# A change to a kernel

A Trainium2 kernel in raw Bass. Each change is traced through the code before it is run; then its result is given, and at the end why.

## The inputs

From the reference program:

~~~python
D_MODEL = 2048
BATCH = 1
SEQ = 512
DEPTH = 1
GLA_HEADS = 4
GLA_DK = D_MODEL // 16
GLA_DV = D_MODEL // 8
GLA_KEY_WIDTH = GLA_HEADS * GLA_DK
GLA_VAL_WIDTH = GLA_HEADS * GLA_DV
GLA_GATE_RANK = 16
GLA_TAU = 16.0
GLA_CHUNK = 64
CONV_WIDTH = D_MODEL // 2
CONV_KERNEL = 31
MIX_WIDTH = GLA_VAL_WIDTH + CONV_WIDTH
IN_WIDTH = 2 * GLA_KEY_WIDTH + 2 * GLA_VAL_WIDTH + GLA_GATE_RANK + 2 * CONV_WIDTH
SPLIT_Q = GLA_KEY_WIDTH
SPLIT_K = 2 * GLA_KEY_WIDTH
SPLIT_V = 2 * GLA_KEY_WIDTH + GLA_VAL_WIDTH
SPLIT_R = 2 * GLA_KEY_WIDTH + 2 * GLA_VAL_WIDTH
SPLIT_A = 2 * GLA_KEY_WIDTH + 2 * GLA_VAL_WIDTH + GLA_GATE_RANK
PEER_HEADS = 8
PEER_NKEYS = 128
PEER_EXPERTS = PEER_NKEYS * PEER_NKEYS
PEER_QDIM = 256
PEER_TOPK = 16
PEER_BLOCK = 128
LN_EPS = 1e-5
DEEPNORM_ALPHA = (2.0 * DEPTH) ** 0.25
DEEPNORM_BETA = (8.0 * DEPTH) ** -0.25
kernel_name = "hymba_gla_conformer_peer_deepnorm"
_drawn_inputs = setup_inputs
def setup_inputs(seed: int = 0) -> dict:
    key = jax.random.key(seed)
    ks = jax.random.split(key, 20)
    def nrm(k, shape, scale):
        return jax.random.normal(k, shape, jnp.float32) * scale
    return {
        "x": nrm(ks[0], (BATCH, SEQ, D_MODEL), 1.0),
        "w_in": nrm(ks[1], (DEPTH, D_MODEL, IN_WIDTH), D_MODEL ** -0.5),
        "w_a2": nrm(ks[2], (DEPTH, GLA_GATE_RANK, GLA_KEY_WIDTH), GLA_GATE_RANK ** -0.5),
        "b_a": nrm(ks[3], (DEPTH, GLA_KEY_WIDTH), 0.1),
        "gla_norm_g": 1.0 + nrm(ks[4], (DEPTH, GLA_VAL_WIDTH), 0.02),
        "conv_w": nrm(ks[5], (DEPTH, CONV_KERNEL, CONV_WIDTH), CONV_KERNEL ** -0.5),
        "conv_b": nrm(ks[6], (DEPTH, CONV_WIDTH), 0.02),
        "conv_ln_g": 1.0 + nrm(ks[7], (DEPTH, CONV_WIDTH), 0.02),
        "conv_ln_b": nrm(ks[8], (DEPTH, CONV_WIDTH), 0.02),
        "w_out": nrm(ks[9], (DEPTH, MIX_WIDTH, D_MODEL), DEEPNORM_BETA * MIX_WIDTH ** -0.5),
        "ln1_g": 1.0 + nrm(ks[10], (DEPTH, D_MODEL), 0.02),
        "ln1_b": nrm(ks[11], (DEPTH, D_MODEL), 0.02),
        "w_q": nrm(ks[12], (DEPTH, D_MODEL, PEER_HEADS * PEER_QDIM), D_MODEL ** -0.5),
        "sub_k1": nrm(ks[13], (DEPTH, PEER_HEADS, PEER_NKEYS, PEER_QDIM // 2), (PEER_QDIM // 2) ** -0.5),
        "sub_k2": nrm(ks[14], (DEPTH, PEER_HEADS, PEER_NKEYS, PEER_QDIM // 2), (PEER_QDIM // 2) ** -0.5),
        "u_tab": nrm(ks[15], (DEPTH, PEER_EXPERTS, D_MODEL), D_MODEL ** -0.5),
        "v_tab": nrm(ks[16], (DEPTH, PEER_EXPERTS, D_MODEL), DEEPNORM_BETA),
        "ln2_g": 1.0 + nrm(ks[17], (DEPTH, D_MODEL), 0.02),
        "ln2_b": nrm(ks[18], (DEPTH, D_MODEL), 0.02),
    }
def setup_inputs(seed=0):
    import zlib
    import numpy as np
    out = dict(_drawn_inputs(seed))
    spreads = {}
    factors = {'gla_norm_g': 3.402,
     'conv_ln_g': 2.992,
     'conv_ln_b': 3.311,
     'ln2_g': 2.824,
     'ln2_b': 2.842}
    for name, (base, spread) in spreads.items():
        noise = np.random.default_rng([zlib.crc32(name.encode()), seed]).standard_normal(out[name].shape)
        drawn = base * np.exp(spread * noise) if base else spread * noise
        out[name] = __import__('jax').numpy.asarray(drawn.astype(out[name].dtype))
    for name, factor in factors.items():
        out[name] = (out[name] * factor).astype(out[name].dtype)
    return out
~~~

## The kernel

This version passes the check below. Parts that the changes do not touch are left out, as marked.

~~~python
from contextlib import ExitStack
import numpy as np
import concourse.bass as bass
from concourse import mybir
from concourse.alu_op_type import AluOpType as ALU
F32 = mybir.dt.float32
F32R = mybir.dt.float32r
U32 = mybir.dt.uint32
I32 = mybir.dt.int32
ACT = mybir.ActivationFunctionType
AX = mybir.AxisListType
P = 128
T = 512
D = 2048
KT = D // P
TB = T // P
CHUNK = 1024
HALF = CHUNK // P
HEADS = 4
DV = 256
GC = 64
NGC = T // GC
TAPS = 31
CT = 8
PH = 8
NK = 128
TOPK = 16
NRAW = 4
NSPLIT = 2
GRP = 8
NGRP = NK // GRP
TILES_IN = 1 + 10 * HEADS
TILES_OUT = KT
TILES_Q = 2 * PH
C_IN = 2 * TILES_IN
C_OUT = 2 * TILES_OUT
C_Q = 2 * TILES_Q
C_HEAD = C_IN + C_OUT + C_Q
C_GRP = 4 * GRP
C_ALL = C_HEAD + NGRP * C_GRP
TG = 64
NTG = T // TG
EPS = 1e-5
ALPHA = 2.0 ** 0.25
TAU = 16.0
LOWEST = -3.0e38
def build(nc, stream, xT, w_a2, b_a, conv_w, vecs_conv, gla_g, ln_vecs, sub_k, out):
    es = ExitStack()
    with es:
        def sem(name):
            return es.enter_context(nc.semaphore(name))
        def sb(name, shape, dt=F32, ctx=es):
            return ctx.enter_context(nc.sbuf_tensor(name, shape, dt))
        xhi = sb("xhi", [P, KT, T], F32R)
        xlo = sb("xlo", [P, KT, T], F32R)
        raw = sb("raw", [P, NRAW, CHUNK])
        whi = sb("whi", [P, NSPLIT, CHUNK], F32R)
        wlo = sb("wlo", [P, NSPLIT, CHUNK], F32R)
        ident = sb("ident", [P, P])
        iota = sb("iota", [P, P])
        lnv = sb("lnv", [P, 4, KT])
        subk = sb("subk", [P, TILES_Q, NK])
        keyT = sb("keyT", [P, 3, T])
        mean_of = sb("mean_of", [P, 3, P])
        rstd = sb("rstd", [P, T])
        eps_col = sb("eps_col", [P, 1])
        front = ExitStack()
        def fb(name, shape, dt=F32):
            return sb(name, shape, dt, front)
# ... lines 70 to 100 left out
        lsq = sb("lsq", [P, 2, T], F32, mid)
        hful = sb("hful", [P, 2, T], F32, mid)
        mid.close()
        ret = ExitStack()
        def rb(name, shape, dt=F32):
            return sb(name, shape, dt, ret)
        score = rb("score", [P, TILES_Q, TB, NK])
# ... lines 108 to 117 left out
        best = rb("best", [P, TB, PH * TOPK])
        pick = rb("pick", [P, PH * TOPK, TOPK])
        keyf = rb("keyf", [P, 3, TB, PH * TOPK])
        gsum = rb("gsum", [P, TB * PH, 1])
        gexp = rb("gexp", [P, TB, PH * TOPK])
        ret.close()
        gat = ExitStack()
        gstage = sb("gstage", [P, 2, NK, TG], F32, gat)
        hotL = sb("hotL", [P, 2, 4, P], F32, gat)
        hotR = sb("hotR", [P, 2, 4, P], F32, gat)
        gat.close()
        pee = ExitStack()
        acc = sb("acc", [P, KT, T], F32, pee)
        shi = sb("shi", [P, GRP, T], F32R, pee)
        slo = sb("slo", [P, GRP, T], F32R, pee)
        gtile = sb("gtile", [P, 4, T], F32, pee)
        act_u = sb("act_u", [P, 2, T], F32, pee)
        s_f = sb("s_f", [P, 2, T], F32, pee)
        ysq = sb("ysq", [P, 2, T], F32, pee)
        pee.close()
        ps = es.enter_context(nc.psum_tensor("ps", [P, 8, T], F32))
        gates = nc.dram_tensor("gates", (NTG, P, NK, TG), F32, kind="Internal").ap()
        raw_landed = [sem(f"raw_landed{s}") for s in range(NRAW)]
        hi_made, lo_made = sem("hi_made"), sem("lo_made")
        split_begun = sem("split_begun")
        chunk_used = sem("chunk_used")
# ... lines 144 to 170 left out
        act_turn = sem("act_turn")
        sc_sub, sc_exp = sem("sc_sub"), sem("sc_exp")
        keys_made, keys_turned, keys_copied = sem("keys_made"), sem("keys_turned"), sem("keys_copied")
        hots_made, g_done, g_copied = sem("hots_made"), sem("g_done"), sem("g_copied")
        gstored = [sem("gstored0"), sem("gstored1")]
        g_landed = [sem(f"g_landed{i}") for i in range(4)]
        acc_ready = sem("acc_ready")
        u_act, s_prod, s_hi, s_lo = sem("u_act"), sem("s_prod"), sem("s_hi"), sem("s_lo")
        part_done, part_read = sem("part_done"), sem("part_read")
        y_sum, y_store, y_out = sem("y_sum"), sem("y_store"), sem("y_out")
        out_stored = sem("out_stored")
        BA, GG, CB, CG, CBB = 0, HEADS, 3 * HEADS, 3 * HEADS + CT, 3 * HEADS + 2 * CT
        HQ, HK, HV0, HV1, HG0, HC0, HG1, HC1, HR0, HR1 = range(10)
        def kv_of(n):
            return ps[:, 2 + 2 * (n % 2) + n // 4, (n // 2 % 2) * DV:(n // 2 % 2 + 1) * DV]
        def tile_of(h, which):
            return 1 + 10 * h + which
        block = es.enter_context(nc.Block())
        @block.sync
        def _(sp):
            for i in range(4):
                half = conv_out if i < 2 else gla_out
                sp.dma_start(half[:, 4 * (i % 2):4 * (i % 2) + 4, :], xT[:, 4 * i:4 * i + 4, :]).then_inc(x_landed[i], 16)
            for c in range(NRAW):
                sp.dma_start(raw[:, c, :], stream[c]).then_inc(raw_landed[c], 16)
            body = stream[NRAW:NRAW + (C_HEAD - NRAW) // NRAW * NRAW].rearrange("(i s) p f -> i s p f", s=NRAW)
            with sp.Fori(0, (C_HEAD - NRAW) // NRAW) as i:
                for s in range(NRAW):
                    sp.wait_ge(lo_made, NRAW * i + s + 1)
                    sp.dma_start(raw[:, s, :], body[i, s]).then_inc(raw_landed[s], 16)
            done = NRAW + (C_HEAD - NRAW) // NRAW * NRAW
            for c in range(done, C_HEAD):
                sp.wait_ge(lo_made, c - NRAW + 1)
                sp.dma_start(raw[:, c % NRAW, :], stream[c]).then_inc(raw_landed[c % NRAW], 16)
            table = stream[C_HEAD:C_ALL].rearrange("(g h s) p f -> g h s p f", g=NGRP, s=2 * NRAW)
            gview = gates.rearrange("n p (g i e) t -> g i e p n t", g=NGRP, e=4)
            def load(g, i, s, gates_too):
                slot = (C_HEAD + s) % NRAW
                sp.wait_ge(lo_made, C_GRP * g + 2 * NRAW * i + (C_HEAD - NRAW + s + 1))
                sp.dma_start(raw[:, slot, :], table[g, i, s]).then_inc(raw_landed[slot], 16)
                if gates_too and s % 2 == 0:
                    e = s // 2
                    sp.wait_ge(s_prod, GRP * g + 4 * i + (e + 1))
                    sp.dma_start(gtile[:, e, :].rearrange("p (n t) -> p n t", t=TG), gview[g, i, e]).then_inc(g_landed[e], 16)
            for half in range(2):
                sp.wait_ge(gstored[half], 16 * NTG // 2)
            with sp.Fori(0, NGRP) as g:
                with sp.Fori(0, GRP // 4) as i:
                    for s in range(2 * NRAW):
                        load(g, i, s, True)
                with sp.Fori(GRP // 4, GRP // 2) as i:
                    for s in range(2 * NRAW):
                        load(g, i, s, False)
            for i in range(4):
                sp.wait_ge(y_out, 4 * i + 4)
                sp.dma_start(out[:, 4 * i:4 * i + 4, :], acc[:, 4 * i:4 * i + 4, :]).then_inc(out_stored, 16)
            sp.wait_ge(out_stored, 64)
        @block.gpsimd
        def _(pool):
            pool.memset(ident[:, :], 0.0)
            pool.memset(causal[:, :, :], 1.0)
            pool.memset(reset[:, :], 1.0)
            pool.memset(eps_col[:, :], EPS)
            pool.memset(mean_of[:, 0, :], 1.0 / DV)
            pool.memset(mean_of[:, 1, :], 1.0 / (CT * P))
            pool.memset(mean_of[:, 2, :], 1.0 / D)
            pool.iota(iota[:, :], pattern=[[1, P]], base=0, channel_multiplier=0,
                      allow_small_or_imprecise_dtypes=True).then_inc(consts, 1)
            pool.wait_ge(consts, 1)
            pool.affine_select(out=ident[:, :], in_=ident[:, :], compare_op=ALU.not_equal, fill=1.0, base=0,
                               pattern=[[-1, P]], channel_multiplier=1)
            pool.memset(reset[:, :].rearrange("p (n c) -> p n c", c=GC)[:, :, 0:1], 0.0)
            pool.affine_select(out=causal[:, :, :], in_=causal[:, :, :], compare_op=ALU.is_ge, fill=0.0,
                               base=0, pattern=[[0, TB], [1, P]], channel_multiplier=-1).then_inc(consts, 1)
            pool.wait_ge(consts, 2)
            pool.memset(causal[0:GC, :, GC:P], 0.0).then_inc(consts, 1)
            pool.wait_ge(consts, 3)
            def split(slot, k, landed, c1):
                pool.wait_ge(chunk_used, c1)
                pool.wait_ge(raw_landed[slot], landed)
                pool.sem_inc(split_begun, 1)
                pool.tensor_scalar(whi[:, k, :], raw[:, slot, :], 1.0, 0.0, ALU.mult, ALU.add).then_inc(hi_made, 1)
                pool.wait_ge(hi_made, c1)
                pool.sem_inc(split_begun, 1)
                pool.tensor_tensor(wlo[:, k, :], raw[:, slot, :], whi[:, k, :].bitcast(F32),
                                   ALU.subtract).then_inc(lo_made, 1)
            total = C_ALL
            with pool.Fori(0, total // NRAW) as i:
                for s in range(NRAW):
                    split(s, s % NSPLIT, 16 * i + 16, NRAW * i + s + 1)
            for c in range(total // NRAW * NRAW, total):
                split(c % NRAW, c % NSPLIT, 16 * (c // NRAW + 1), c + 1)
        @block.tensor
        def _(pe):
            pe.sem_inc(chunk_used, NSPLIT)
            def tile(c0, bank, wait_x=None):
                for half in range(2):
                    pe.wait_ge(lo_made, c0 + half + 1)
                    for j in range(HALF):
                        k = half * HALF + j
                        if wait_x:
                            pe.wait_ge(wait_x, k + 1)
                        w, wl = whi[:, half, j * P:(j + 1) * P], wlo[:, half, j * P:(j + 1) * P]
                        pe.matmul(ps[:, bank, :], w, xhi[:, k, :], start=(k == 0), stop=False)
                        pe.matmul(ps[:, bank, :], w, xlo[:, k, :], start=False, stop=False)
                        last = pe.matmul(ps[:, bank, :], wl, xhi[:, k, :], start=False, stop=(k == KT - 1))
                        if j == HALF - 1 and half == 0:
                            last.then_inc(chunk_used, 1)
                last.then_inc(chunk_used, 1)
            def tile_n(n, wait_x=None):
                if n >= 2:
                    pe.wait_ge(bank_read[n % 2], n // 2)
                tile(2 * n, n % 2, wait_x)
            pe.wait_ge(consts, 3)
            pe.wait_ge(small_landed, 16 * 7)
# ... lines 286 to 341 left out
            def column_mean(src, n, which, bank, made, made0, done, used=None):
                for k in range(n):
                    pe.wait_ge(made, made0 + k + 1)
                    last = pe.matmul(ps[:, bank, :], mean_of[:, which, :], src(k), start=(k == 0), stop=(k == n - 1))
                    if used is not None and k < n - 1:
                        last.then_inc(used, 1)
                last.then_inc(done, 1)
# ... lines 349 to 362 left out
            def key_scores(m):
                pe.wait_ge(qk_copied, m + 1)
                if m >= 2:
                    pe.wait_ge(s_copied, m - 1)
                for b in range(TB):
                    last = pe.matmul(ps[:, 2 + m % 2, b * P:(b + 1) * P], qk[:, m % 2, b * P:(b + 1) * P],
                                     subk[:, m, :], start=True, stop=True)
                last.then_inc(s_done, 1)
            for m in range(TILES_Q):
                tile_n(TILES_IN + TILES_OUT + m, h_lo if m == 0 else None)
                if m >= 1:
                    key_scores(m - 1)
            key_scores(TILES_Q - 1)
            pe.wait_ge(keys_made, 1)
            for i in range(3):
                for b in range(TB):
                    last = pe.transpose(ps[:, 4 + i, b * P:(b + 1) * P], keyf[:, i, b, :], ident[:, :])
            last.then_inc(keys_turned, 1)
            pe.wait_ge(keys_copied, 1)
            pe.sem_inc(g_done, 2)
            with pe.Fori(0, T // 8) as i:
                for s in range(2):
                    pe.wait_ge(hots_made, 2 * i + (s + 1))
                    pe.wait_ge(g_copied, 2 * i + (s + 1))
                    for q in range(4):
                        last = pe.matmul(ps[:, 4 + s, q * P:(q + 1) * P], hotL[:, s, q, :], hotR[:, s, q, :],
                                         start=True, stop=True)
                    last.then_inc(g_done, 1)
            with pe.Fori(0, NGRP) as g:
                with pe.Fori(0, GRP // 2) as i:
                    for e in range(2):
                        pe.wait_ge(u_act, GRP * g + 2 * i + (e + 1))
                        tile(C_GRP * g + 4 * i + (C_HEAD + 2 * e), e)
                with pe.Fori(0, GRP // 2) as i:
                    for j in range(2):
                        pe.wait_ge(part_read, GRP * g + 2 * i + (j + 1))
                        for q in range(2):
                            pe.wait_ge(lo_made, C_GRP * g + 4 * i + (C_HEAD + 2 * GRP + 2 * j + q + 1))
                            for ee in range(4):
                                e = 4 * q + ee
                                pe.wait_ge(s_lo, GRP * g + (e + 1))
                                for d in range(2):
                                    cols = slice((2 * ee + d) * P, (2 * ee + d + 1) * P)
                                    o = ps[:, 2 + 2 * j + d, :]
                                    pe.matmul(o, whi[:, q, cols], shi[:, e, :], start=(e == 0), stop=False)
                                    pe.matmul(o, whi[:, q, cols], slo[:, e, :], start=False, stop=False)
                                    last = pe.matmul(o, wlo[:, q, cols], shi[:, e, :], start=False, stop=(e == GRP - 1))
                            last.then_inc(chunk_used, 1)
            pe.wait_ge(y_sum, 1)
            for k in range(KT):
                last = pe.matmul(ps[:, 6, :], mean_of[:, 2, :], acc[:, k, :], start=(k == 0), stop=(k == KT - 1))
# ... lines 414 to 419 left out
        def _(act):
            steps = [0]
            def step(ins):
                steps[0] += 1
                ins.then_inc(act_step, 1)
                act.wait_ge(act_step, steps[0])
# ... lines 426 to 433 left out
            def evacuate(n, out_ap, func=ACT.Copy, **kw):
                act.wait_ge(chunk_used, NSPLIT + 2 * n + 2)
                return act.activation(out_ap, ps[:, n % 2, :], func, **kw)
# ... lines 437 to 444 left out
                def n_of(w):
                    return tile_of(h, w)
# ... lines 447 to 518 left out
            for k in range(KT):
# ... lines 520 to 523 left out
                act.wait_ge(h_full, k + 1)
                act.activation(xhi[:, k, :], hful[:, k % 2, :], ACT.Copy).then_inc(h_hi, 1)
            def copy_scores(m):
                act.wait_ge(s_done, m + 1)
                act.activation(score[:, m, :, :], ps[:, 2 + m % 2, :].rearrange("p (b k) -> p b k", k=NK),
                               ACT.Copy).then_inc(s_copied, 1)
            for m in range(TILES_Q):
                n = TILES_IN + TILES_OUT + m
# ... lines 532 to 540 left out
            copy_scores(TILES_Q - 1)
            act.wait_ge(sc_sub, 1)
            act.activation(gexp[:, :, :], best[:, :, :], ACT.Exp).then_inc(sc_exp, 1)
            act.wait_ge(keys_turned, 1)
            act.activation(keyT[:, :, :], ps[:, 4:7, :], ACT.Copy).then_inc(keys_copied, 1)
            act.wait_ge(keys_copied, 1)
            act.sem_inc(g_copied, 2)
            def gate_stage(n, half):
                with act.Fori(0, TG // 8) as i:
                    for s in range(2):
                        act.wait_ge(g_done, 2 * i + TG // 4 * n + (s + 3))
                        act.sem_inc(act_turn, 1)
                        act.activation(gstage[:, half, :, :].rearrange("p k (i s q) -> p k i s q", s=2, q=4)[:, :, i, s, :],
                                       ps[:, 4 + s, :].rearrange("p (q k) -> p k q", q=4), ACT.Copy).then_inc(g_copied, 1)
            for n in range(NTG):
                half = n % 2
                if n >= 2:
                    act.wait_ge(gstored[half], 16 * (n // 2))
                gate_stage(n, half)
                act.wait_ge(g_copied, TG // 4 * (n + 1) + 2)
                act.dma_start(gates[n], gstage[:, half, :, :]).then_inc(gstored[half], 16)
            for half in range(2):
                act.wait_ge(gstored[half], 16 * NTG // 2)
            act.wait_ge(acc_ready, 1)
            act.sem_inc(u_act, 2)
            with act.Fori(0, NGRP) as g:
                for e in range(GRP):
                    act.wait_ge(chunk_used, C_GRP * g + (NSPLIT + C_HEAD + 2 * e + 2))
                    act.wait_ge(s_prod, GRP * g + (e + 3))
                    act.sem_inc(act_turn, 1)
                    act.activation(act_u[:, e % 2, :], ps[:, e % 2, :], ACT.Gelu).then_inc(u_act, 1)
                    act.wait_ge(s_prod, GRP * g + (e + 5))
                    act.sem_inc(act_turn, 1)
                    act.activation(shi[:, e, :], s_f[:, e % 2, :], ACT.Copy).then_inc(s_hi, 1)
            for k in range(KT):
                act.wait_ge(centred, HEADS + CT + KT + k + 1)
                if k >= 2:
                    act.wait_ge(v_turned, HEADS + CT + KT + k - 1)
                act.activation(ysq[:, k % 2, :], acc[:, k, :], ACT.Square).then_inc(squared, 1)
            act.wait_ge(v_turned, HEADS + CT + 2 * KT)
            act.activation(rstd[:, :], ps[:, 7, :], ACT.Sqrt, bias=eps_col[:, 0:1]).then_inc(rooted, 1)
            for k in range(KT):
                act.wait_ge(y_sum, k + 2)
                act.activation(acc[:, k, :], acc[:, k, :], ACT.Identity, bias=lnv[:, 3, k:k + 1]).then_inc(y_out, 1)
        @block.vector
        def _(dve):
            steps = [0]
            def step(ins):
                steps[0] += 1
                ins.then_inc(dve_step, 1)
                dve.wait_ge(dve_step, steps[0])
# ... lines 592 to 600 left out
            def chunks(a):
                return a.rearrange("p (n c) -> p n c", c=GC)
# ... lines 603 to 614 left out
                def n_of(w):
                    return tile_of(h, w)
# ... lines 617 to 635 left out
                def gated(j, w):
                    dve.wait_ge(chunk_used, NSPLIT + 2 * n_of(w) + 2)
                    dve.wait_ge(bank_read[n_of(w - 1) % 2], n_of(w - 1) // 2 + 1)
                    dve.tensor_tensor(cpad[:, j, TAPS - 1:], ps[:, n_of(w) % 2, :], sg[:, :],
                                      ALU.mult).then_inc(bank_read[n_of(w) % 2], 1)
                    dve.wait_ge(bank_read[n_of(w) % 2], n_of(w) // 2 + 1)
                    dve.sem_inc(c_ready, 1)
# ... lines 643 to 674 left out
            def centre(buf, k, done0, count):
                dve.tensor_tensor(buf[:, k, :], buf[:, k, :], ps[:, 2, :], ALU.subtract).then_inc(centred, 1)
# ... lines 677 to 709 left out
            for k in range(KT):
                dve.wait_ge(h_hi, k + 1)
                dve.tensor_tensor(xlo[:, k, :], hful[:, k % 2, :], xhi[:, k, :].bitcast(F32),
                                  ALU.subtract).then_inc(h_lo, 1)
            def top16(src, spare, vals, idx):
                step(dve.max(vals[:, 0:8], src))
                dve.max_index(idx[:, 0:8], vals[:, 0:8], src)
                step(dve.match_replace(spare, vals[:, 0:8], src, LOWEST))
                step(dve.max(vals[:, 8:16], spare))
                step(dve.max_index(idx[:, 8:16], vals[:, 8:16], spare))
# ... lines 720 to 730 left out
                                           topv[:, b, m, :].unsqueeze(1).to_broadcast([P, TOPK, TOPK]), ALU.add))
                    r = slice(h * TOPK, (h + 1) * TOPK)
                    top16(cand[:, :], cut2[:, :], best[:, b, r], posi[:, b, r])
            step(dve.tensor_copy(topf[:, :, :, :], topi[:, :, :, :]))
            for half in range(2):
                if half == 0:
                    step(dve.tensor_single_scalar(posx[:, :, :], posi[:, :, :], 4, ALU.logical_shift_right))
# ... lines 738 to 744 left out
                    keys = topf[:, b, :, :].rearrange("p (h two) j -> p h two j", two=2)[:, :, half, :]
                    step(dve.tensor_tensor(p4, p4, keys.unsqueeze(2).to_broadcast([P, PH, TOPK, TOPK]), ALU.mult))
                    step(dve.tensor_reduce(keyf[:, half, b, :], pick[:, :, :], AX.X, ALU.add))
            b3 = best[:, :, :].rearrange("p b (h k) -> p (b h) k", k=TOPK)
            step(dve.tensor_copy(gsum[:, :, :], b3[:, :, 0:1]))
            dve.tensor_tensor(b3, b3, gsum[:, :, :].to_broadcast([P, TB * PH, TOPK]), ALU.subtract).then_inc(sc_sub, 1)
            dve.wait_ge(sc_exp, 1)
            e3 = gexp[:, :, :].rearrange("p b (h k) -> p (b h) k", k=TOPK)
            step(dve.tensor_reduce(gsum[:, :, 0], e3, AX.X, ALU.add))
            step(dve.reciprocal(gsum[:, :, 0], gsum[:, :, 0]))
            dve.tensor_tensor(keyf[:, 2, :, :].rearrange("p b (h k) -> p (b h) k", k=TOPK), e3,
                              gsum[:, :, :].to_broadcast([P, TB * PH, TOPK]), ALU.mult).then_inc(keys_made, 1)
            dve.wait_ge(keys_copied, 1)
            kv4 = keyT[:, :, :].rearrange("p c (i s q) -> p c i s q", s=2, q=4)
            with dve.Fori(0, T // 8) as i:
                for s in range(2):
                    dve.wait_ge(g_done, 2 * i + (s + 1))
                    for q in range(4):
                        dve.tensor_scalar(hotL[:, s, q, :], iota[:, :], kv4[:, 0, i, s, q:q + 1],
                                          kv4[:, 2, i, s, q:q + 1], ALU.is_equal, ALU.mult)
                        last = dve.tensor_scalar(hotR[:, s, q, :], iota[:, :], kv4[:, 1, i, s, q:q + 1], None, ALU.is_equal)
                    last.then_inc(hots_made, 1)
            for half in range(2):
                dve.wait_ge(gstored[half], 16 * NTG // 2)
            for k in range(KT):
                dve.tensor_scalar(acc[:, k, :], xhi[:, k, :].bitcast(F32), ALPHA, None, ALU.mult)
            last = None
            for k in range(KT):
                if k == 0:
                    step(dve.memset(act_u[:, :, :], 0.0))
                last = dve.scalar_tensor_tensor(out=acc[:, k, :], in0=xlo[:, k, :].bitcast(F32), scalar=ALPHA,
                                                in1=acc[:, k, :], op0=ALU.mult, op1=ALU.add)
            last.then_inc(acc_ready, 1)
            dve.wait_ge(acc_ready, 1)
            dve.sem_inc(s_prod, 4)
            dve.sem_inc(part_read, 2)
            with dve.Fori(0, NGRP) as g:
                for e in range(GRP):
                    dve.wait_ge(u_act, GRP * g + (e + 3))
                    dve.wait_ge(g_landed[e % 4], 32 * g + 16 * (e // 4 + 1))
                    dve.tensor_tensor(s_f[:, e % 2, :], act_u[:, e % 2, :], gtile[:, e % 4, :], ALU.mult).then_inc(s_prod, 1)
                    dve.wait_ge(s_hi, GRP * g + (e + 1))
                    dve.tensor_tensor(slo[:, e, :], s_f[:, e % 2, :], shi[:, e, :].bitcast(F32), ALU.subtract).then_inc(s_lo, 1)
                for j in range(GRP):
                    dve.wait_ge(chunk_used, C_GRP * g + (NSPLIT + C_HEAD + 2 * GRP + 2 * j + 2))
                    dve.tensor_tensor(acc[:, 2 * j:2 * j + 2, :], acc[:, 2 * j:2 * j + 2, :],
                                      ps[:, 2 + 2 * (j % 2):4 + 2 * (j % 2), :], ALU.add).then_inc(part_read, 1)
            dve.wait_ge(part_read, NGRP * GRP + 2)
            dve.sem_inc(y_sum, 1)
            dve.wait_ge(mean_done, HEADS + 3)
            for k in range(KT):
                dve.tensor_tensor(acc[:, k, :], acc[:, k, :], ps[:, 6, :], ALU.subtract).then_inc(centred, 1)
            dve.wait_ge(rooted, HEADS + 3)
            step(dve.reciprocal(rstd[:, :], rstd[:, :]))
            for k in range(KT):
                dve.wait_ge(squared, HEADS + CT + KT + k + 1)
                dve.scalar_tensor_tensor(out=acc[:, k, :], in0=acc[:, k, :], scalar=lnv[:, 2, k:k + 1],
                                         in1=rstd[:, :], op0=ALU.mult, op1=ALU.mult).then_inc(y_sum, 1)
def pack(w):
    m = w.shape[1] // P
    return w.reshape(2, HALF, P, m, P).transpose(3, 0, 2, 1, 4).reshape(2 * m, P, CHUNK)
def pack_tables(u, v):
    u = u.reshape(NK, NGRP, GRP, 2, HALF, P).transpose(1, 2, 3, 5, 4, 0).reshape(NGRP, 2 * GRP, P, CHUNK)
    v = v.reshape(NK, NGRP, 2, 4, KT // 2, 2 * P).transpose(1, 4, 2, 0, 3, 5).reshape(NGRP, KT, P, CHUNK)
    return np.concatenate([u, v], axis=1).reshape(NGRP * C_GRP, P, CHUNK)
def columns(v):
    return v.reshape(-1, P).T
def mixer_order(w_in):
    q, k, v, r, a, c_val, c_gate = np.split(w_in, [512, 1024, 2048, 3072, 3088, 4112], axis=1)
    tiles = [a, np.zeros((D, P - a.shape[1]), w_in.dtype)]
    for h in range(HEADS):
        tiles += [q[:, h * P:(h + 1) * P], k[:, h * P:(h + 1) * P], v[:, h * DV:(h + 1) * DV]]
        for m in (2 * h, 2 * h + 1):
            tiles += [c_gate[:, m * P:(m + 1) * P], c_val[:, m * P:(m + 1) * P]]
        tiles.append(r[:, h * DV:(h + 1) * DV])
    return np.concatenate(tiles, axis=1)
def kernel(x, w_in, w_a2, b_a, gla_norm_g, conv_w, conv_b, conv_ln_g, conv_ln_b, w_out,
# ... lines 822 to 842 left out
    args = [nc.dram_tensor(k, v.shape, mybir.dt.from_np(v.dtype), kind="ExternalInput").ap()
            for k, v in data.items()]
    out = nc.dram_tensor("out", (P, KT, T), F32, kind="ExternalOutput").ap()
# ... lines 846 to 850 left out
~~~

## The check

Each version is built for the chip and then run in the instruction-level simulator with its race detector on. The run must end, and the outputs must be finite and agree with the reference within bounds. A version can fail by a data race, a semaphore race, a deadlock, NaN or inf, wrong values, a read of memory that it has not written, or a refusal by the build. The simulator fills memory that was never written with NaN and refuses most reads of bytes that still belong to an earlier tile.

## Change 1, to the kernel above

~~~diff
--- before.py
+++ after.py
@@ -37,9 +37,17 @@
 C_Q = 2 * TILES_Q
 C_HEAD = C_IN + C_OUT + C_Q
 C_GRP = 4 * GRP
-C_ALL = C_HEAD + NGRP * C_GRP
 TG = 64
 NTG = T // TG
+QB = 4
+BATCHES = (3, 3, 2, 3, 3, 2)
+EARLY_FREE = 8
+EARLY = EARLY_FREE + NTG * len(BATCHES) // 2
+EGRP = EARLY // GRP
+C_EARLY = C_HEAD
+C_LATE = C_EARLY + 2 * EARLY
+C_MAIN = C_LATE + EGRP * 2 * GRP
+C_ALL = C_MAIN + (NGRP - EGRP) * C_GRP
 EPS = 1e-5
 ALPHA = 2.0 ** 0.25
 TAU = 16.0
@@ -60,7 +68,6 @@
         iota = sb("iota", [P, P])
         lnv = sb("lnv", [P, 4, KT])
         subk = sb("subk", [P, TILES_Q, NK])
-        keyT = sb("keyT", [P, 3, T])
         mean_of = sb("mean_of", [P, 3, P])
         rstd = sb("rstd", [P, T])
         eps_col = sb("eps_col", [P, 1])
@@ -101,6 +108,8 @@
         lsq = sb("lsq", [P, 2, T], F32, mid)
         hful = sb("hful", [P, 2, T], F32, mid)
         mid.close()
+        act_u = sb("act_u", [P, 2, T])
+        keyT = sb("keyT", [P, 3, T])
         ret = ExitStack()
         def rb(name, shape, dt=F32):
             return sb(name, shape, dt, ret)
@@ -123,20 +132,21 @@
         ret.close()
         gat = ExitStack()
         gstage = sb("gstage", [P, 2, NK, TG], F32, gat)
-        hotL = sb("hotL", [P, 2, 4, P], F32, gat)
-        hotR = sb("hotR", [P, 2, 4, P], F32, gat)
+        hotL = sb("hotL", [P, 4, QB, P], F32, gat)
+        hotR = sb("hotR", [P, 4, QB, P], F32, gat)
         gat.close()
         pee = ExitStack()
         acc = sb("acc", [P, KT, T], F32, pee)
         shi = sb("shi", [P, GRP, T], F32R, pee)
         slo = sb("slo", [P, GRP, T], F32R, pee)
         gtile = sb("gtile", [P, 4, T], F32, pee)
-        act_u = sb("act_u", [P, 2, T], F32, pee)
+        atile = sb("atile", [P, 4, T], F32, pee)
         s_f = sb("s_f", [P, 2, T], F32, pee)
         ysq = sb("ysq", [P, 2, T], F32, pee)
         pee.close()
         ps = es.enter_context(nc.psum_tensor("ps", [P, 8, T], F32))
         gates = nc.dram_tensor("gates", (NTG, P, NK, TG), F32, kind="Internal").ap()
+        early_acts = nc.dram_tensor("early_acts", (EARLY, P, T), F32, kind="Internal").ap()
         raw_landed = [sem(f"raw_landed{s}") for s in range(NRAW)]
         hi_made, lo_made = sem("hi_made"), sem("lo_made")
         split_begun = sem("split_begun")
@@ -174,6 +184,8 @@
         hots_made, g_done, g_copied = sem("hots_made"), sem("g_done"), sem("g_copied")
         gstored = [sem("gstored0"), sem("gstored1")]
         g_landed = [sem(f"g_landed{i}") for i in range(4)]
+        a_landed = [sem(f"a_landed{i}") for i in range(4)]
+        acts_stored = [sem("acts_stored0"), sem("acts_stored1")]
         acc_ready = sem("acc_ready")
         u_act, s_prod, s_hi, s_lo = sem("u_act"), sem("s_prod"), sem("s_hi"), sem("s_lo")
         part_done, part_read = sem("part_done"), sem("part_read")
@@ -202,25 +214,41 @@
             for c in range(done, C_HEAD):
                 sp.wait_ge(lo_made, c - NRAW + 1)
                 sp.dma_start(raw[:, c % NRAW, :], stream[c]).then_inc(raw_landed[c % NRAW], 16)
-            table = stream[C_HEAD:C_ALL].rearrange("(g h s) p f -> g h s p f", g=NGRP, s=2 * NRAW)
             gview = gates.rearrange("n p (g i e) t -> g i e p n t", g=NGRP, e=4)
-            def load(g, i, s, gates_too):
+            aview = early_acts.rearrange("(g i e) p t -> g i e p t", i=GRP // 4, e=4)
+            def load(src, c, s):
                 slot = (C_HEAD + s) % NRAW
-                sp.wait_ge(lo_made, C_GRP * g + 2 * NRAW * i + (C_HEAD - NRAW + s + 1))
-                sp.dma_start(raw[:, slot, :], table[g, i, s]).then_inc(raw_landed[slot], 16)
-                if gates_too and s % 2 == 0:
-                    e = s // 2
-                    sp.wait_ge(s_prod, GRP * g + 4 * i + (e + 1))
-                    sp.dma_start(gtile[:, e, :].rearrange("p (n t) -> p n t", t=TG), gview[g, i, e]).then_inc(g_landed[e], 16)
+                sp.wait_ge(lo_made, c - (NRAW - 1))
+                sp.dma_start(raw[:, slot, :], src).then_inc(raw_landed[slot], 16)
+            def load_gates(g, i, e):
+                sp.wait_ge(s_prod, GRP * g + 4 * i + (e + 1))
+                sp.dma_start(gtile[:, e, :].rearrange("p (n t) -> p n t", t=TG), gview[g, i, e]).then_inc(g_landed[e], 16)
+            early = stream[C_EARLY:C_LATE].rearrange("(i s) p f -> i s p f", s=NRAW)
+            with sp.Fori(0, 2 * EARLY // NRAW) as i:
+                for s in range(NRAW):
+                    load(early[i, s], NRAW * i + (C_EARLY + s), s)
             for half in range(2):
                 sp.wait_ge(gstored[half], 16 * NTG // 2)
-            with sp.Fori(0, NGRP) as g:
+                sp.wait_ge(acts_stored[half], 16 * EARLY // 2)
+            late = stream[C_LATE:C_MAIN].rearrange("(g h s) p f -> g h s p f", g=EGRP, s=2 * NRAW)
+            with sp.Fori(0, EGRP) as g:
                 with sp.Fori(0, GRP // 4) as i:
                     for s in range(2 * NRAW):
-                        load(g, i, s, True)
+                        if s % 2 == 0:
+                            load_gates(g, i, s // 2)
+                            sp.dma_start(atile[:, s // 2, :], aview[g, i, s // 2]).then_inc(a_landed[s // 2], 16)
+                    for s in range(2 * NRAW):
+                        load(late[g, i, s], 2 * GRP * g + 2 * NRAW * i + (C_LATE + s), s)
+            main = stream[C_MAIN:C_ALL].rearrange("(g h s) p f -> g h s p f", g=NGRP - EGRP, s=2 * NRAW)
+            with sp.Fori(0, NGRP - EGRP) as g:
+                with sp.Fori(0, GRP // 4) as i:
+                    for s in range(2 * NRAW):
+                        load(main[g, i, s], C_GRP * g + 2 * NRAW * i + (C_MAIN + s), s)
+                        if s % 2 == 0:
+                            load_gates(g + EGRP, i, s // 2)
                 with sp.Fori(GRP // 4, GRP // 2) as i:
                     for s in range(2 * NRAW):
-                        load(g, i, s, False)
+                        load(main[g, i, s], C_GRP * g + 2 * NRAW * i + (C_MAIN + s), s)
             for i in range(4):
                 sp.wait_ge(y_out, 4 * i + 4)
                 sp.dma_start(out[:, 4 * i:4 * i + 4, :], acc[:, 4 * i:4 * i + 4, :]).then_inc(out_stored, 16)
@@ -263,8 +291,10 @@
         @block.tensor
         def _(pe):
             pe.sem_inc(chunk_used, NSPLIT)
-            def tile(c0, bank, wait_x=None):
+            def tile(c0, bank, wait_x=None, between=None):
                 for half in range(2):
+                    if between and half == 1:
+                        between()
                     pe.wait_ge(lo_made, c0 + half + 1)
                     for j in range(HALF):
                         k = half * HALF + j
@@ -373,41 +403,63 @@
                 if m >= 1:
                     key_scores(m - 1)
             key_scores(TILES_Q - 1)
+            with pe.Fori(0, EARLY_FREE // 2) as i:
+                for e in range(2):
+                    pe.wait_ge(u_act, 2 * i + (e + 1))
+                    tile(4 * i + (C_EARLY + 2 * e), e)
             pe.wait_ge(keys_made, 1)
             for i in range(3):
                 for b in range(TB):
                     last = pe.transpose(ps[:, 4 + i, b * P:(b + 1) * P], keyf[:, i, b, :], ident[:, :])
             last.then_inc(keys_turned, 1)
             pe.wait_ge(keys_copied, 1)
-            pe.sem_inc(g_done, 2)
-            with pe.Fori(0, T // 8) as i:
-                for s in range(2):
-                    pe.wait_ge(hots_made, 2 * i + (s + 1))
-                    pe.wait_ge(g_copied, 2 * i + (s + 1))
-                    for q in range(4):
-                        last = pe.matmul(ps[:, 4 + s, q * P:(q + 1) * P], hotL[:, s, q, :], hotR[:, s, q, :],
-                                         start=True, stop=True)
-                    last.then_inc(g_done, 1)
-            with pe.Fori(0, NGRP) as g:
+            pe.sem_inc(g_done, 4)
+            per = TG // QB
+            et = len(BATCHES) // 2
+            with pe.Fori(0, NTG // 2) as i:
+                made = [0]
+                def batches(n):
+                    for _ in range(n):
+                        s = made[0] % 4
+                        pe.wait_ge(hots_made, 2 * per * i + (made[0] + 1))
+                        pe.wait_ge(g_copied, 2 * per * i + (made[0] + 1))
+                        for q in range(QB):
+                            last = pe.matmul(ps[:, 4 + s, q * P:(q + 1) * P], hotL[:, s, q, :], hotR[:, s, q, :],
+                                             start=True, stop=True)
+                        last.then_inc(g_done, 1)
+                        made[0] += 1
+                for e in range(2 * et):
+                    pe.wait_ge(u_act, 2 * et * i + (EARLY_FREE + e + 1))
+                    tile(4 * et * i + (C_EARLY + 2 * EARLY_FREE + 2 * e), e % 2,
+                         between=lambda: batches(BATCHES[2 * e % len(BATCHES)]))
+                    batches(BATCHES[(2 * e + 1) % len(BATCHES)])
+            def v_part(p0, c0, s0, j):
+                pe.wait_ge(part_read, p0 + 1)
+                for q in range(2):
+                    pe.wait_ge(lo_made, c0 + (q + 1))
+                    for ee in range(4):
+                        e = 4 * q + ee
+                        pe.wait_ge(s_lo, s0 + (e + 1))
+                        for d in range(2):
+                            cols = slice((2 * ee + d) * P, (2 * ee + d + 1) * P)
+                            o = ps[:, 2 + 2 * j + d, :]
+                            pe.matmul(o, whi[:, q, cols], shi[:, e, :], start=(e == 0), stop=False)
+                            pe.matmul(o, whi[:, q, cols], slo[:, e, :], start=False, stop=False)
+                            last = pe.matmul(o, wlo[:, q, cols], shi[:, e, :], start=False, stop=(e == GRP - 1))
+                    last.then_inc(chunk_used, 1)
+            with pe.Fori(0, EGRP) as g:
+                with pe.Fori(0, GRP // 2) as i:
+                    for j in range(2):
+                        v_part(GRP * g + 2 * i + j, 2 * GRP * g + 4 * i + (C_LATE + 2 * j), GRP * g, j)
+            with pe.Fori(EGRP, NGRP) as g:
                 with pe.Fori(0, GRP // 2) as i:
                     for e in range(2):
                         pe.wait_ge(u_act, GRP * g + 2 * i + (e + 1))
-                        tile(C_GRP * g + 4 * i + (C_HEAD + 2 * e), e)
+                        tile(C_GRP * g + 4 * i + (C_MAIN - EGRP * C_GRP + 2 * e), e)
                 with pe.Fori(0, GRP // 2) as i:
                     for j in range(2):
-                        pe.wait_ge(part_read, GRP * g + 2 * i + (j + 1))
-                        for q in range(2):
-                            pe.wait_ge(lo_made, C_GRP * g + 4 * i + (C_HEAD + 2 * GRP + 2 * j + q + 1))
-                            for ee in range(4):
-                                e = 4 * q + ee
-                                pe.wait_ge(s_lo, GRP * g + (e + 1))
-                                for d in range(2):
-                                    cols = slice((2 * ee + d) * P, (2 * ee + d + 1) * P)
-                                    o = ps[:, 2 + 2 * j + d, :]
-                                    pe.matmul(o, whi[:, q, cols], shi[:, e, :], start=(e == 0), stop=False)
-                                    pe.matmul(o, whi[:, q, cols], slo[:, e, :], start=False, stop=False)
-                                    last = pe.matmul(o, wlo[:, q, cols], shi[:, e, :], start=False, stop=(e == GRP - 1))
-                            last.then_inc(chunk_used, 1)
+                        v_part(GRP * g + 2 * i + j, C_GRP * g + 4 * i + (C_MAIN - EGRP * C_GRP + 2 * GRP + 2 * j),
+                               GRP * g, j)
             pe.wait_ge(y_sum, 1)
             for k in range(KT):
                 last = pe.matmul(ps[:, 6, :], mean_of[:, 2, :], acc[:, k, :], start=(k == 0), stop=(k == KT - 1))
@@ -541,31 +593,69 @@
             copy_scores(TILES_Q - 1)
             act.wait_ge(sc_sub, 1)
             act.activation(gexp[:, :, :], best[:, :, :], ACT.Exp).then_inc(sc_exp, 1)
+            act.sem_inc(u_act, 2)
+            def early_gelu(t, turn, e):
+                act.wait_ge(chunk_used, 2 * t + (NSPLIT + C_EARLY + 2))
+                if turn is not None:
+                    act.wait_ge(acts_stored[e], turn)
+                act.sem_inc(act_turn, 1)
+                act.activation(act_u[:, e, :], ps[:, e, :], ACT.Gelu).then_inc(u_act, 1)
+                act.wait_ge(u_act, t + 3)
+                act.sem_inc(act_turn, 1)
+            for t in range(2):
+                early_gelu(t, None, t)
+                act.dma_start(early_acts[t], act_u[:, t, :]).then_inc(acts_stored[t], 16)
+            first = early_acts[0:EARLY_FREE].rearrange("(i e) p t -> i e p t", e=2)
+            with act.Fori(1, EARLY_FREE // 2) as i:
+                for e in range(2):
+                    early_gelu(2 * i + e, 16 * i, e)
+                    act.dma_start(first[i, e], act_u[:, e, :]).then_inc(acts_stored[e], 16)
             act.wait_ge(keys_turned, 1)
             act.activation(keyT[:, :, :], ps[:, 4:7, :], ACT.Copy).then_inc(keys_copied, 1)
             act.wait_ge(keys_copied, 1)
-            act.sem_inc(g_copied, 2)
-            def gate_stage(n, half):
-                with act.Fori(0, TG // 8) as i:
-                    for s in range(2):
-                        act.wait_ge(g_done, 2 * i + TG // 4 * n + (s + 3))
+            act.sem_inc(g_copied, 4)
+            per = TG // QB
+            et = len(BATCHES) // 2
+            rest = early_acts[EARLY_FREE:EARLY].rearrange("(i e) p t -> i e p t", e=2 * et)
+            blocks = gates.rearrange("(i half) p k t -> i half p k t", half=2)
+            def gate_stages(i, first_turn):
+                made = [0]
+                def batches(n):
+                    for _ in range(n):
+                        b = made[0]
+                        half, q0 = b // per, b % per * QB
+                        if b % per == 0 and not first_turn:
+                            act.wait_ge(gstored[half], 16 * i)
+                        act.wait_ge(g_done, 2 * per * i + (b + 5))
                         act.sem_inc(act_turn, 1)
-                        act.activation(gstage[:, half, :, :].rearrange("p k (i s q) -> p k i s q", s=2, q=4)[:, :, i, s, :],
-                                       ps[:, 4 + s, :].rearrange("p (q k) -> p k q", q=4), ACT.Copy).then_inc(g_copied, 1)
-            for n in range(NTG):
-                half = n % 2
-                if n >= 2:
-                    act.wait_ge(gstored[half], 16 * (n // 2))
-                gate_stage(n, half)
-                act.wait_ge(g_copied, TG // 4 * (n + 1) + 2)
-                act.dma_start(gates[n], gstage[:, half, :, :]).then_inc(gstored[half], 16)
+                        act.activation(gstage[:, half, :, q0:q0 + QB], ps[:, 4 + b % 4, :].rearrange("p (q k) -> p k q", q=QB),
+                                       ACT.Copy).then_inc(g_copied, 1)
+                        made[0] += 1
+                        if made[0] % per == 0:
+                            act.wait_ge(g_copied, 2 * per * i + (made[0] + 4))
+                            act.dma_start(blocks[i, half], gstage[:, half, :, :]).then_inc(gstored[half], 16)
+                for e in range(2 * et):
+                    batches(BATCHES[2 * e % len(BATCHES)])
+                    early_gelu(2 * et * i + (EARLY_FREE + e), 16 * et * i + 16 * (EARLY_FREE // 2 + e // 2), e % 2)
+                    act.dma_start(rest[i, e], act_u[:, e % 2, :]).then_inc(acts_stored[e % 2], 16)
+                    batches(BATCHES[(2 * e + 1) % len(BATCHES)])
+            gate_stages(0, True)
+            with act.Fori(1, NTG // 2) as i:
+                gate_stages(i, False)
             for half in range(2):
                 act.wait_ge(gstored[half], 16 * NTG // 2)
+                act.wait_ge(acts_stored[half], 16 * EARLY // 2)
             act.wait_ge(acc_ready, 1)
-            act.sem_inc(u_act, 2)
-            with act.Fori(0, NGRP) as g:
+            with act.Fori(0, EGRP) as g:
                 for e in range(GRP):
-                    act.wait_ge(chunk_used, C_GRP * g + (NSPLIT + C_HEAD + 2 * e + 2))
+                    if e == 0:
+                        act.wait_ge(chunk_used, 2 * GRP * g + (NSPLIT + C_LATE))
+                    act.wait_ge(s_prod, GRP * g + (e + 5))
+                    act.sem_inc(act_turn, 1)
+                    act.activation(shi[:, e, :], s_f[:, e % 2, :], ACT.Copy).then_inc(s_hi, 1)
+            with act.Fori(EGRP, NGRP) as g:
+                for e in range(GRP):
+                    act.wait_ge(chunk_used, C_GRP * g + (NSPLIT + C_MAIN - EGRP * C_GRP + 2 * e + 2))
                     act.wait_ge(s_prod, GRP * g + (e + 3))
                     act.sem_inc(act_turn, 1)
                     act.activation(act_u[:, e % 2, :], ps[:, e % 2, :], ACT.Gelu).then_inc(u_act, 1)
@@ -731,6 +821,9 @@
                                            topv[:, b, m, :].unsqueeze(1).to_broadcast([P, TOPK, TOPK]), ALU.add))
                     r = slice(h * TOPK, (h + 1) * TOPK)
                     top16(cand[:, :], cut2[:, :], best[:, b, r], posi[:, b, r])
+            b3 = best[:, :, :].rearrange("p b (h k) -> p (b h) k", k=TOPK)
+            step(dve.tensor_copy(gsum[:, :, :], b3[:, :, 0:1]))
+            dve.tensor_tensor(b3, b3, gsum[:, :, :].to_broadcast([P, TB * PH, TOPK]), ALU.subtract).then_inc(sc_sub, 1)
             step(dve.tensor_copy(topf[:, :, :, :], topi[:, :, :, :]))
             for half in range(2):
                 if half == 0:
@@ -745,9 +838,6 @@
                     keys = topf[:, b, :, :].rearrange("p (h two) j -> p h two j", two=2)[:, :, half, :]
                     step(dve.tensor_tensor(p4, p4, keys.unsqueeze(2).to_broadcast([P, PH, TOPK, TOPK]), ALU.mult))
                     step(dve.tensor_reduce(keyf[:, half, b, :], pick[:, :, :], AX.X, ALU.add))
-            b3 = best[:, :, :].rearrange("p b (h k) -> p (b h) k", k=TOPK)
-            step(dve.tensor_copy(gsum[:, :, :], b3[:, :, 0:1]))
-            dve.tensor_tensor(b3, b3, gsum[:, :, :].to_broadcast([P, TB * PH, TOPK]), ALU.subtract).then_inc(sc_sub, 1)
             dve.wait_ge(sc_exp, 1)
             e3 = gexp[:, :, :].rearrange("p b (h k) -> p (b h) k", k=TOPK)
             step(dve.tensor_reduce(gsum[:, :, 0], e3, AX.X, ALU.add))
@@ -755,11 +845,11 @@
             dve.tensor_tensor(keyf[:, 2, :, :].rearrange("p b (h k) -> p (b h) k", k=TOPK), e3,
                               gsum[:, :, :].to_broadcast([P, TB * PH, TOPK]), ALU.mult).then_inc(keys_made, 1)
             dve.wait_ge(keys_copied, 1)
-            kv4 = keyT[:, :, :].rearrange("p c (i s q) -> p c i s q", s=2, q=4)
-            with dve.Fori(0, T // 8) as i:
-                for s in range(2):
-                    dve.wait_ge(g_done, 2 * i + (s + 1))
-                    for q in range(4):
+            kv4 = keyT[:, :, :].rearrange("p c (i s q) -> p c i s q", s=4, q=QB)
+            with dve.Fori(0, T // (4 * QB)) as i:
+                for s in range(4):
+                    dve.wait_ge(g_done, 4 * i + (s + 1))
+                    for q in range(QB):
                         dve.tensor_scalar(hotL[:, s, q, :], iota[:, :], kv4[:, 0, i, s, q:q + 1],
                                           kv4[:, 2, i, s, q:q + 1], ALU.is_equal, ALU.mult)
                         last = dve.tensor_scalar(hotR[:, s, q, :], iota[:, :], kv4[:, 1, i, s, q:q + 1], None, ALU.is_equal)
@@ -767,28 +857,36 @@
             for half in range(2):
                 dve.wait_ge(gstored[half], 16 * NTG // 2)
             for k in range(KT):
-                dve.tensor_scalar(acc[:, k, :], xhi[:, k, :].bitcast(F32), ALPHA, None, ALU.mult)
-            last = None
-            for k in range(KT):
-                if k == 0:
-                    step(dve.memset(act_u[:, :, :], 0.0))
+                last = dve.tensor_scalar(acc[:, k, :], xhi[:, k, :].bitcast(F32), ALPHA, None, ALU.mult)
+            step(last)
+            for k in range(KT):
                 last = dve.scalar_tensor_tensor(out=acc[:, k, :], in0=xlo[:, k, :].bitcast(F32), scalar=ALPHA,
                                                 in1=acc[:, k, :], op0=ALU.mult, op1=ALU.add)
             last.then_inc(acc_ready, 1)
             dve.wait_ge(acc_ready, 1)
             dve.sem_inc(s_prod, 4)
             dve.sem_inc(part_read, 2)
-            with dve.Fori(0, NGRP) as g:
+            def multiply(g, e, src):
+                dve.tensor_tensor(s_f[:, e % 2, :], src, gtile[:, e % 4, :], ALU.mult).then_inc(s_prod, 1)
+                dve.wait_ge(s_hi, GRP * g + (e + 1))
+                dve.tensor_tensor(slo[:, e, :], s_f[:, e % 2, :], shi[:, e, :].bitcast(F32), ALU.subtract).then_inc(s_lo, 1)
+            def add_parts(c0):
+                for j in range(GRP):
+                    dve.wait_ge(chunk_used, c0 + (2 * j + 2))
+                    dve.tensor_tensor(acc[:, 2 * j:2 * j + 2, :], acc[:, 2 * j:2 * j + 2, :],
+                                      ps[:, 2 + 2 * (j % 2):4 + 2 * (j % 2), :], ALU.add).then_inc(part_read, 1)
+            with dve.Fori(0, EGRP) as g:
+                for e in range(GRP):
+                    dve.wait_ge(a_landed[e % 4], 32 * g + 16 * (e // 4 + 1))
+                    dve.wait_ge(g_landed[e % 4], 32 * g + 16 * (e // 4 + 1))
+                    multiply(g, e, atile[:, e % 4, :])
+                add_parts(2 * GRP * g + (NSPLIT + C_LATE))
+            with dve.Fori(EGRP, NGRP) as g:
                 for e in range(GRP):
                     dve.wait_ge(u_act, GRP * g + (e + 3))
                     dve.wait_ge(g_landed[e % 4], 32 * g + 16 * (e // 4 + 1))
-                    dve.tensor_tensor(s_f[:, e % 2, :], act_u[:, e % 2, :], gtile[:, e % 4, :], ALU.mult).then_inc(s_prod, 1)
-                    dve.wait_ge(s_hi, GRP * g + (e + 1))
-                    dve.tensor_tensor(slo[:, e, :], s_f[:, e % 2, :], shi[:, e, :].bitcast(F32), ALU.subtract).then_inc(s_lo, 1)
-                for j in range(GRP):
-                    dve.wait_ge(chunk_used, C_GRP * g + (NSPLIT + C_HEAD + 2 * GRP + 2 * j + 2))
-                    dve.tensor_tensor(acc[:, 2 * j:2 * j + 2, :], acc[:, 2 * j:2 * j + 2, :],
-                                      ps[:, 2 + 2 * (j % 2):4 + 2 * (j % 2), :], ALU.add).then_inc(part_read, 1)
+                    multiply(g, e, act_u[:, e % 2, :])
+                add_parts(C_GRP * g + (NSPLIT + C_MAIN - EGRP * C_GRP + 2 * GRP))
             dve.wait_ge(part_read, NGRP * GRP + 2)
             dve.sem_inc(y_sum, 1)
             dve.wait_ge(mean_done, HEADS + 3)
@@ -806,7 +904,8 @@
 def pack_tables(u, v):
     u = u.reshape(NK, NGRP, GRP, 2, HALF, P).transpose(1, 2, 3, 5, 4, 0).reshape(NGRP, 2 * GRP, P, CHUNK)
     v = v.reshape(NK, NGRP, 2, 4, KT // 2, 2 * P).transpose(1, 4, 2, 0, 3, 5).reshape(NGRP, KT, P, CHUNK)
-    return np.concatenate([u, v], axis=1).reshape(NGRP * C_GRP, P, CHUNK)
+    parts = [u[:EGRP], v[:EGRP], np.concatenate([u[EGRP:], v[EGRP:]], axis=1)]
+    return np.concatenate([p.reshape(-1, P, CHUNK) for p in parts])
 def columns(v):
     return v.reshape(-1, P).T
 def mixer_order(w_in):
~~~

### Trace

1. Diff in order.
 - Constants: QB=4, BATCHES, EARLY, EGRP, C_EARLY, C_LATE, C_MAIN, C_ALL.
 - SBUF: `act_u` becomes permanent and `keyT` moves, both after `mid.close()`; `hotL`/`hotR` grow to four slots; `atile` is new.
 - DRAM and semaphores: `early_acts`, `a_landed[4]`, `acts_stored[2]`.
 - SP: early loads, late groups (gates, stored activations, v chunks), main groups.
 - PE: `between` in `tile`; early tiles alone, then early tiles mixed with gate batches in banks 4..7; `v_part`.
 - ACT: `early_gelu`, `gate_stages`, late `shi` loop, main loop.
 - DVE: `sc_sub` block moved up, four-slot hots, `multiply`, `add_parts`, late and main loops; the `act_u` memset is gone.
 - Host: `pack_tables` reordered.

2. Constants. NGRP=16, GRP=8, NTG=8. EARLY = 8 + 8*6//2 = 32, so EGRP=4. C_HEAD = 82+32+32 = 146 = C_EARLY. C_LATE = 210, C_MAIN = 210+64 = 274, C_ALL = 274+12*32 = 658. The old total was 146+512 = 658. `pack_tables` gives 64 u chunks, 64 v chunks, then 384. The regions agree.

3. Space in the last phase. Permanent per partition: xhi and xlo 65536, raw 16384, whi and wlo 16384, ident and iota 1024, lnv 1024*0.25=256, subk 8192, mean_of 1536, rstd 2048, eps_col 4, act_u 4096, keyT 6144, total 121604. `pee`: 32768+16384+16384+8192+8192+4096+4096 = 90112. The sum is 211716 against about 212,800 (about 208 KiB), so the printed tensors fit with about 1,100 bytes left. Lines 70 to 100 are left out; nothing printed exceeds the limit.

4. Do `act_u` and `keyT`, now over `mid` bytes, meet old readers? ACT first writes `act_u` after `act.wait_ge(sc_sub, 1)`, which DVE raises after its top-16 work, itself behind all the `hful` reads. `keyT` comes later still. The bytes are free.

5. Early tiles alone. PE tile t waits `u_act` >= t+1: 2 from `sem_inc(u_act, 2)` plus gelus through t-2 gives t+1, so bank t%2 has been read. ACT waits `chunk_used` >= 2t+2+146+2, exactly tile t finished. The store follows `wait_ge(u_act, t + 3)`, which is the gelu's completion. Reuse of `act_u[e]` at i=1 waits `acts_stored[e]` >= 16, the first store landed in full; at most one store per slot is in flight.

6. Mixed section. Calls over e=0..5 use BATCHES twice, 32 batches per trip, 4 trips = 128. PE batch b waits `g_copied` >= b+1 with 4 given in advance, so copy b-4 is done; DVE waits `g_done` >= b+1, so matmul b-4 is done before the hot slot is rewritten; ACT waits `g_done` >= b+5. Banks 4+s stay below 8. For i=0, e=0: PE does half 0, 3 batches, half 1, 3 batches; ACT does 3 copies, the gelu, 3 copies. Could they lock? PE's fifth batch needs copy 0 and ACT's gelu needs PE's half 1, which comes before it. They interleave. Turn values for t=8+6i+e are 16*(3i+4+e//2) = 16*(t//2), right at i=0 (64) and at i=3, e=5 (240). Totals reach 256 = 16*EARLY//2.

7. Does anything overwrite the hots early? `gtile` sits at offset 65536 of `pee`, the bytes of `hotL`, and `atile` those of `hotR`. SP's first gate load waits `s_prod` >= 1, raised after `acc_ready`, which follows the full `gstored` waits, hence every gate matmul. Ordered. DRAM reads of `gates` and `early_acts` follow SP's waits for 64 and 256. For `acc`, the new `step(last)` orders the scaled writes before the in-place adds; the memset formerly gave that wait.

8. SP early loads: chunk c=146+4i+s into slot (146+s)%4 = c%4, behind `lo_made` >= c-3. C_LATE and C_MAIN are also 2 modulo 4, so slots match in all regions.

9. Late groups, SP order at g=0, i=0: four gate loads and four `atile` loads for e=0..3, then eight `load(late[g, i, s], ...)`, all before i=1 issues gates and activations for e=4..7. Can all eight v chunks be issued without e=4..7? The wait is `sp.wait_ge(lo_made, c - (NRAW - 1))`, with c = 210+s.
 - s=0..3 needs `lo_made` >= 207..210, met by the early chunks.
 - s=4 needs 211: chunk 210 split, and Pool waits `chunk_used` >= 211. PE has 2+210 = 212. Passes.
 - s=5 needs 212: Pool waits 212. Passes.
 - s=6 needs 213: Pool waits `chunk_used` >= 213, so chunk 210 must be used.
 - s=7 needs 214: Pool waits `chunk_used` >= 214, so chunk 211 must be used.

10. Who uses chunks 210 and 211? PE's first `v_part` at g=0, i=0, j=0 has c0=210. With q=0 it uses chunk 210 and waits `s_lo` >= 1..4; these come from e=0..3, whose tiles have been requested. Then `last.then_inc(chunk_used, 1)` brings 213 and s=6 proceeds. With q=1 it takes chunk 211 and e = 4..7, with `pe.wait_ge(s_lo, s0 + (e + 1))` asking for 5.

11. Where does the fifth `s_lo` come from? DVE at e=4 executes `dve.wait_ge(a_landed[e % 4], 32 * g + 16 * (e // 4 + 1))`, a wait for `a_landed[0]` >= 32. Only one `atile` load for slot 0 has been issued, giving 16. The second is in SP's i=1 trip, behind the s=7 load. That load needs `lo_made` 214, which needs `chunk_used` 214, which needs PE past `s_lo` 5, which needs the second `atile` load. The circle is SP -> Pool -> PE -> DVE -> SP.

12. Does raw buffering give slack that step 9 missed? Four raw slots and two split slots hold chunks 211..216 once 210 is used: 211 and 212 are split, 213..216 are in raw. Chunk 217 (s=7) needs slot 1, held by chunk 213, whose split waits for chunk 211's slot. The count confirms the block. The removed loader issued gates e=0..3 and e=4..7 among u chunks, whose use needs no `s_lo`; all gates of a group were requested before its first v chunk. The late path has no u chunks to stand between.

13. Remaining places. Late ACT waits `chunk_used` >= 16g+212 before rewriting `shi`, right for the preceding group. `add_parts` bases match the `v_part` counts: 212+2 for the first part. The main group base 274-128 = 146 gives 274 at g=4. Main loads keep gates beside the u chunks, before v. No second fault appears in these lines.

14. Ranking. The early phase, traced in steps 5 to 8, shows no race or wrong count before the late groups. The circle of steps 9 to 12 is fixed by in-order queues and exact counts, so it arises on every schedule at g=0, before any output is stored. The forecast is a hang with SP at its eighth late v load, Pool waiting on `chunk_used`, PE on `s_lo`, and DVE on `a_landed[0]`.

Verdict before the run: it deadlocks (chance of passing: 3 in 100).

### Result

The version deadlocked.

~~~text
DeadlockException: Deadlock detected!
simulate(): machine quiescent with 17 timeline(s) still parked — deadlock:
  Core 0: PL waits for PE, PE waits for DVE, DVE waits for SP, SP waits for PL.
  The program has branches, so an instruction said to be still to come may never run.
  Core 0: PL is stuck at I-579 (EventSemaphore, just before kernel.py:280): chunk_used (Sem107) is 213 and must be >= 214. PE I-5633 (Matmult, kernel.py:448) adds 1 on each pass of its loop, and PE is stuck in that loop at I-5640; 11 more instructions would add to it.
  Core 0: PE is stuck at I-5640 (Matmult, kernel.py:446): s_lo (Sem185) is 4 and must be >= 5. DVE I-9821 (TensorTensor, kernel.py:872) adds 1 on each pass of its loop, and DVE is stuck in that loop at I-9846; 15 more instructions would add to it.
  Core 0: DVE is stuck at I-9846 (EventSemaph
~~~

## Trying a fix

Steps 9 to 11 found this circle. The message matches: Pool has `chunk_used` 213 of 214, PE `s_lo` 4 of 5, DVE waits for SP; the text is cut there. Both trips' gate and `atile` loads must be issued before the late group's first v chunk.

~~~diff
--- before.py
+++ after.py
@@ -238,4 +238,5 @@
                             load_gates(g, i, s // 2)
                             sp.dma_start(atile[:, s // 2, :], aview[g, i, s // 2]).then_inc(a_landed[s // 2], 16)
+                with sp.Fori(0, GRP // 4) as i:
                     for s in range(2 * NRAW):
                         load(late[g, i, s], 2 * GRP * g + 2 * NRAW * i + (C_LATE + s), s)
~~~

SP now requests all eight activation and gate tiles of a group before any of its v chunks. The second four wait only for products 0 to 3, which need the previous group's chunks, already requested, and none of the current ones. Chunk order, slots and counts stay as they were, and no space is added. The risk is a race or wrong value in the late or main groups, which never ran; their printed counts agree. Chance of passing: 90 in 100.

The patched version passed the check.

The pass bears out that issuing both trips' gates and activations ahead of the v chunks breaks the circle; it was not run on a chip. The "must" of the try is too strict: by the counts of step 9, the loads for e=4..7 need only come before the group's eighth v load. The patch cures the fault. It gives up the overlap of a group's first six v loads with its products 0 to 3; the seventh already had to wait for those products, through the use of the group's first chunk. Main groups need no mending. The forecast's "which never ran" is false for the first late group: PE had used chunk 210, and four `s_lo` increments had landed.

## Why change 1 failed

Each queue runs in order, so a load may stand behind a wait only if that wait can be met without the load. The rule comes from the code's in-order queues and waits. Before the change, the gates for e=4..7 were issued among u chunks, whose use needs no `s_lo`. The Trainium skill's page on debugging hangs names unsatisfiable semaphore waits as a cause, so a chip would hang too (not run).

The trace in hindsight. The verdict was right, and steps 9 to 12 decided it. The space sum 121604 + 90112 = 211716 stands for the printed tensors, and lines 70 to 100 stay unseen there. The run got as far as the first late group, which settles that the early phase does not lock. Step 13 found no second fault, and the patched version passed.

To carry over. When loads of two kinds share one in-order queue through a ring of few slots, find for each load which chunk must be consumed before it can be issued. Then check that everything the consumer of that chunk needs is requested on that queue ahead of the load. Checking the first chunk alone would have missed this fault, since chunk 210 could be used and chunk 211 could not.
